# A change to a kernel

A Trainium2 kernel in raw Bass. Each change is traced through the code before it is run; then its result is given, and at the end why.

## The inputs

From the reference program:

~~~python
D_MODEL = 1024
BATCH = 1
SEQ = 512
DEPTH = 2
GRID_W = 64
CTX_LEN = 256
EPS = 1e-6
FOURIER_HEADS = 4
FOURIER_HEAD_DIM = D_MODEL // 8
FOURIER_WIDTH = FOURIER_HEADS * FOURIER_HEAD_DIM
HEAD_DIM = 64
N_Q_HEADS = (D_MODEL // 2) // HEAD_DIM
N_KV_HEADS = 2
GQA_GROUP = N_Q_HEADS // N_KV_HEADS
ATTN_WIDTH = N_Q_HEADS * HEAD_DIM
KV_WIDTH = N_KV_HEADS * HEAD_DIM
Q_END = FOURIER_WIDTH + ATTN_WIDTH
IN_WIDTH = Q_END + 2 * KV_WIDTH
MIX_WIDTH = FOURIER_WIDTH + ATTN_WIDTH
WINDOW = 128
BLOCK = 128
ROPE_THETA = 10000.0
POOL_WINDOWS = (2, 4, 8, 16)
POOL_GROUP = D_MODEL // len(POOL_WINDOWS)
FFN_HIDDEN = ((-(-8 * D_MODEL // 3)) + 255) // 256 * 256
N_EVEN = (DEPTH + 1) // 2
N_ODD = DEPTH // 2
DEPTH_2 = 1
MEM_LEN = 256
NSA_HEADS = 8
NSA_KV_HEADS = 2
NSA_GROUP = NSA_HEADS // NSA_KV_HEADS
SB_HEADS = 8
MIX_WIDTH_2 = (NSA_HEADS + SB_HEADS) * HEAD_DIM
CMP_LEN = 32
CMP_STRIDE = 16
CMP_HIDDEN = 256
SEL_BLOCK = 64
SEL_TOPK = 16
WINDOW_2 = 512
Q_BLOCK = 128
def setup_inputs(seed=0):
    out = dict(first_inputs(seed))
    for name, value in second_inputs(seed + 1).items():
        if name != "x":
            out[name + "_2"] = value
    return out
def setup_inputs(seed=0):
    import zlib
    import numpy as np
    out = dict(_drawn_inputs(seed))
    spreads = {}
    factors = {'ctx': 3.263,
     'norm_mix_g': 3.261,
     'attn_sink': 64.0,
     'nsa_q_norm_2': 8.0,
     'nsa_kc_norm_2': 8.0,
     'nsa_ks_norm_2': 8.0,
     'nsa_kw_norm_2': 8.0,
     'cmp_pos_k_2': 8.0,
     'cmp_pos_v_2': 3.285,
     'mem_x_norm_2': 8.0,
     'mem_kv_norm_2': 8.0,
     'mem_q_norm_2': 8.0,
     'mem_k_norm_2': 8.0,
     'ffn2_norm_2': 3.237}
    for name, (base, spread) in spreads.items():
        noise = np.random.default_rng([zlib.crc32(name.encode()), seed]).standard_normal(out[name].shape)
        drawn = base * np.exp(spread * noise) if base else spread * noise
        out[name] = __import__('jax').numpy.asarray(drawn.astype(out[name].dtype))
    for name, factor in factors.items():
        out[name] = (out[name] * factor).astype(out[name].dtype)
    return out
~~~

## The kernel

This version passes the check below. Parts that the changes do not touch are left out, as marked.

~~~python
from contextlib import ExitStack
import numpy as np
import concourse.bass as bass
from concourse import mybir
ALU = mybir.AluOpType
ACT = mybir.ActivationFunctionType
AXX = mybir.AxisListType.X
F32 = mybir.dt.float32
F32R = mybir.dt.float32r
BF16 = mybir.dt.bfloat16
I32 = mybir.dt.int32
P = 128
T = 512
# ... lines 14 to 19 left out
SLOT = 2048
NEG = -1e30
EPS = 1e-6
# ... lines 23 to 31 left out
CST = {"ident": 0, "ones": 128, "bd": 256, "eps": 384, "one": 385, "freq": 386, "valid": 387, "zero": 388, "half": 389, "pick": 390}
NCST = 394
# ... lines 34 to 50 left out
    def up(self, *keys):
        return self._raise(1, keys)
# ... lines 53 to 58 left out
        self.kind, self.src, self.tag = kind, src, tag
# ... lines 60 to 65 left out
        src = A["ada_w"][layer, k * 256:(k + 1) * 256, j * 1024:(j + 1) * 1024]
# ... lines 67 to 120 left out
def program(nc, A, out, tables):
    ctx = ExitStack()
    with ctx:
        def signal(name):
            return Signal(ctx.enter_context(nc.semaphore(name)), tables.setdefault(name, {}))
        MM, ST, SC, PT, AO = (signal(n) for n in ("pe_product", "pe_statistic", "pe_scores", "pe_turned", "pe_attended"))
        WHI, AX, AE, EX, AF = (signal(n) for n in ("act_weight_hi", "act_split", "act_copied", "act_exp", "act_function"))
        WLO, VX, VE, VS, VA, VF = (signal(n) for n in ("dve_weight_lo", "dve_split", "dve_copied", "dve_softmax",
                                                       "dve_modulation", "dve_result"))
# ... lines 130 to 133 left out
        LAND = {n: signal("landed_" + n) for n in ("consts", "mem", "x", "ctx", "masks", "b1", "kTs", "kcTs", "band", "b2", "w2c",
                                                   "sel", "pos", "ksT", "kwT", "out")}
        def sb(name, shape, dt=F32, stack=ctx):
            return stack.enter_context(nc.sbuf_tensor(name, shape, dt))
# ... lines 138 to 140 left out
        pb = [ps[:, i * 512:(i + 1) * 512] for i in range(8)]
# ... lines 142 to 146 left out
        raw = [sbr(f"raw{i}", [P, SLOT]) for i in range(2)]
        acc = sbr("acc", [P, 1024])
        vec = sbr("vec", [P, NVEC])
        cst = sbr("cst", [P, NCST])
# ... lines 151 to 157 left out
        tmp = [sbr(f"tmp{i}", [P, 512]) for i in range(4)]
        ssum = sbr("ssum", [P, 512])
        sm = sbr("sm", [P, 2, 16])
        hs = sbr("hs", [P, 6, 8])
# ... lines 162 to 167 left out
        part = ExitStack()
# ... lines 169 to 175 left out
        part = ExitStack()
# ... lines 177 to 208 left out
        q2 = sb("q2", [P, 4, T], F32, second)
        ksT = sb("ksT", [P, 2, T], F32, second)
        kwT = sb("kwT", [P, 2, T], F32, second)
# ... lines 212 to 214 left out
        rcol = sb("rcol", [P, 4], F32, second)
        qsT = sb("qsT", [P, 4, T], F32, second)
        ksbT = sb("ksbT", [P, 4, T], F32, second)
        vsb = sb("vsb", [P, 4, T], F32, second)
        kcC = sb("kcC", [P, 2 * NCMP], F32, second)
        vcC = sb("vcC", [32, 256], F32, second)
        hid = sb("hid", [P, 2, 2 * NCMP], F32, second)
        part = ExitStack()
        kcr = sb("kcr", [P, 2, T], F32, part)
        kb = sb("kb", [P, 16, 2 * NCMP], F32, part)
        kbh = sb("kbh", [P, 16, 2 * NCMP], F32R, part)
        kbl = sb("kbl", [P, 16, 2 * NCMP], F32R, part)
# ... lines 227 to 232 stand in the diff
        pt2 = sb("pt2", [P, 2, 4 * T], F32, part)
        part.close()
        second.close()
        part = ExitStack()
        qm = sb("qm", [P, 2, T], F32, part)
        pr3 = sb("pr3", [P, 2, 4, LC], F32, part)
        pt3 = sb("pt3", [P, 2, 2 * T], F32, part)
        oh = sb("oh", [P, 2, T], F32R, part)
# ... lines 241 to 245 left out
        gq8, eh = cf[:, 0:1], hs[:, 5, 0:4]
# ... lines 247 to 249 left out
        ident = cst[:, 0:128]
        def v_(name, c=0, w=1):
            return vec[:, VEC[name][0] + c:VEC[name][0] + c + w]
        def k_(name):
            return cst[:, CST[name]:CST[name] + 1]
# ... lines 255 to 265 left out
        before = {c: chunks[i - 1] for i, c in enumerate(chunks) if i}
# ... lines 267 to 274 left out
        def act_weights(e, u):
            while at["act"] < len(worder) and worder[at["act"]] <= u:
# ... lines 277 to 281 left out
                e.copy(wh[k % 2][:, 0:n], raw[i % 2][:, 0:n]).then_inc(*WHI.up(i))
# ... lines 283 to 288 left out
        def pool_unit(e, i):
            layer, j, k = units[i].tag
            e.wait_ge(*RAW[i % 2][i])
            for kk in range(2):
                w = raw[i % 2][:, kk * 1024:(kk + 1) * 1024]
                col = sc[:, 2 * k + kk, 0:1]
                if 2 * k + kk == 0:
                    e.wait_ge(*MM[("ada", *before[layer, j])])
                    e.tensor_scalar(acc[:, :], w, col, None, ALU.mult).then_inc(*GA.up((i, kk)))
                else:
                    e.tensor_scalar(w, w, col, None, ALU.mult).then_inc(*GA.up(("row", i, kk)))
                    e.wait_ge(*GA["row", i, kk])
                    e.tensor_tensor(acc[:, :], acc[:, :], w, ALU.add).then_inc(
                        *GA.up((i, kk), *([i, ("sum", layer, j, k)] if kk else [])))
        def dve_units(e, u):
            while at["dve"] <= u:
# ... lines 305 to 308 left out
                r = raw[i % 2]
# ... lines 310 to 313 left out
                elif units[i].kind == "ada":
                    layer, j, k = units[i].tag
                    e.wait_ge(*RAW[i % 2][i])
                    for kk in range(2):
                        w = r[:, kk * 1024:(kk + 1) * 1024]
                        col = sc[:, 2 * k + kk, 0:1]
                        if 2 * k + kk == 0:
# ... lines 321 to 323 left out
                            e.tensor_scalar(acc[:, :], w, col, None, ALU.mult).then_inc(*VA.up((i, kk)))
                        else:
                            e.wait_ge(*(VA[i, 0] if kk else rows_summed(max(p for p in range(i) if units[p].kind == "ada"), 1)))
                            e.scalar_tensor_tensor(out=acc[:, :], in0=w, scalar=col, in1=acc[:, :], op0=ALU.mult,
                                                   op1=ALU.add).then_inc(*VA.up((i, kk), *([i, ("sum", layer, j, k)] if kk else [])))
        def dve_quarter(e, i, q):
# ... lines 330 to 333 left out
            m = e.tensor_tensor(wl[s][:, c], raw[i % 2][:, c], wh[s][:, c].bitcast(F32), ALU.subtract)
# ... lines 335 to 364 left out
        def pe_modulation(e, layer, j, bank=7):
# ... lines 366 to 371 left out
        def dve_modulation(e, layer, j, bank=7):
# ... lines 373 to 375 left out
            e.tensor_tensor(ada[layer][:, j * 8:j * 8 + 8], pb[bank][:, 256:512:32], v_("ab1" if layer else "ab0", j * 8, 8),
                            ALU.add).then_inc(*VA.up(("m", layer, j)))
# ... lines 378 to 392 left out
        def pe_proj(e, bank, u, col, src_h, src_l, stage=None, nk=NC, k0=0, start=True, stop=True, n=T, kw=0):
# ... lines 394 to 419 left out
        def pe_sums(e, key, src, heads, n, at=0):
# ... lines 421 to 424 left out
            m.then_inc(*ST.up(("sums", key)))
        def act_root(e, key, i, heads, n, mean, at=0):
            nb = (n + P - 1) // P
            w = P if nb > 1 else n
            e.wait_ge(*ST["sums", key])
            e.activation(hs[0:w, i, 0:nb * heads], pb[7][0:w, at:at + nb * heads], ACT.Sqrt,
                         bias=cst[0:w, CST["eps"]:CST["eps"] + 1], scale=1.0 / mean).then_inc(*AF.up(("root", key)))
        def dve_token_term(e, stage):
            e.wait_ge(*(AF["root", stage] if stage == 3 else ST["sums", stage]))
            e.tensor_scalar(eh, pb[7][:, 0:4], EPS / D, EPS * EPS, ALU.mult, ALU.add).then_inc(*VF.up(("token term", stage)))
        def dve_head_mean(e, key, i, stage):
            e.wait_ge(*ST["sums", key])
            e.wait_ge(*VF["token term", stage])
            e.scalar_tensor_tensor(out=hs[:, i, :].rearrange("p (b h) -> p b h", h=2),
                                   in0=pb[7][:, 8 * i:8 * i + 8].rearrange("p (b h) -> p b h", h=2), scalar=1.0 / 64,
                                   in1=eh.unsqueeze(2).broadcast_to([P, 4, 2]), op0=ALU.mult, op1=ALU.add).then_inc(
                                       *VF.up(("mean", key)))
        def act_head_root(e, key, i):
            e.wait_ge(*VF["mean", key])
            e.activation(hs[:, i, :], hs[:, i, :], ACT.Sqrt).then_inc(*AF.up(("root", key)))
        def act_head_in(e, key, bank, dst, sq):
            e.wait_ge(*MM["in2", key])
            e.activation(tmp[sq][:, :], pb[bank], ACT.Square).then_inc(*AF.up(("square", key)))
            e.copy(dst, pb[bank]).then_inc(*AE.up(("raw", key)))
        def dve_inverse(e, key, i, heads, n):
            nb = (n + P - 1) // P
            w = P if nb > 1 else n
            h = hs[0:w, i, 0:nb * heads]
            e.wait_ge(*AF["root", key])
            e.reciprocal(h, h).then_inc(*VF.up(("inverse", key)))
        def pe_spread(e, key, i, heads, n, bank, o=0):
# ... lines 456 to 462 left out
            m.then_inc(*ST.up(("spread", key)))
        def act_squares(e, key, src, n, ready, tmp_free, ssum_free):
            e.wait_ge(*ready)
            for c in range(NC):
                if c == 0:
                    if ssum_free:
                        e.wait_ge(*ssum_free)
                    e.activation(ssum[:, 0:n], src[:, c, 0:n], ACT.Square).then_inc(*AF.up(("square", key, c)))
                else:
                    if c > 2:
                        e.wait_ge(*VF["square", key, c - 2])
                    elif tmp_free:
                        e.wait_ge(*tmp_free)
                    e.activation(tmp[2 + c % 2][:, 0:n], src[:, c, 0:n], ACT.Square).then_inc(*AF.up(("square", key, c)))
        def dve_squares(e, key, n):
            for c in range(1, NC):
                e.wait_ge(*AF["square", key, c])
                if c > 1:
                    e.wait_ge(*VF["square", key, c - 1])
                e.tensor_tensor(ssum[:, 0:n], ssum[:, 0:n], tmp[2 + c % 2][:, 0:n], ALU.add).then_inc(*VF.up(("square", key, c)))
# ... lines 483 to 490 left out
        def dve_norm(e, key, src, n, factor, shift, dh, dl, bank):
            def scaled(c):
                if c > 2:
                    e.wait_ge(*VX[key, c - 3])
                e.scalar_tensor_tensor(out=tmp[c % 3][:, 0:n], in0=src[:, c, 0:n], scalar=factor(c), in1=pb[bank][:, 0:n],
                                       op0=ALU.mult, op1=ALU.mult).then_inc(*VF.up(("scaled", key, c)))
            e.wait_ge(*ST["spread", key])
# ... lines 498 to 510 left out
        def dve_factors(e, o, g, src, j, key):
            e.scalar_tensor_tensor(out=cf[:, o:o + 8], in0=src[:, j * 8:j * 8 + 8], scalar=1.0, in1=v_(g, 0, 8), op0=ALU.add,
                                   op1=ALU.mult).then_inc(*VF.up(("factors", key)))
        def dve_head_scaled(e, key, src, gain, n, bank=6):
            e.wait_ge(*ST["spread", key])
            e.scalar_tensor_tensor(out=src, in0=src, scalar=gain, in1=pb[bank][:, 0:n], op0=ALU.mult,
                                   op1=ALU.mult).then_inc(*VF.up(("normed", key)))
        def pe_head_spread(e, key, i, n, bank=6):
            e.wait_ge(*VF["inverse", key])
            pe_spread(e, key, i, 2, n, bank)
        def pe_rope(e, key, rot, src, n=T, bank=5):
            e.matmul(pb[bank][:, 0:n], rot, src, start=True, stop=True).then_inc(*ST.up(("rot", key)))
        def dve_rope(e, key, i, src, cos, sin, scale, n=T, bank=5):
            e.wait_ge(*ST["rot", key])
            e.scalar_tensor_tensor(out=tmp[i][:, 0:n], in0=pb[bank][:, 0:n], scalar=scale, in1=sin, op0=ALU.mult,
                                   op1=ALU.mult).then_inc(*VF.up(("rotated", key)))
            e.scalar_tensor_tensor(out=src, in0=src, scalar=scale, in1=cos, op0=ALU.mult, op1=ALU.mult).then_inc(
                *VF.up(("rope a", key)))
            e.wait_ge(*VF["rope a", key])
            e.tensor_tensor(src, src, tmp[i][:, 0:n], ALU.add).then_inc(*VF.up(("rope", key)))
# ... lines 531 to 559 left out
        def dve_max(e, J):
            for g in range(J.heads):
# ... lines 562 to 565 left out
                else:
                    e.tensor_reduce(m, ps[:, o:o + J.width], AXX, ALU.max).then_inc(*VS.up((J.name, "raw max", J.n, g)))
                    e.wait_ge(*VS[J.name, "raw max", J.n, g])
                    e.tensor_scalar(m, m, J.sink[:, g:g + 1], -1.0, ALU.max, ALU.mult).then_inc(
# ... lines 570 to 581 left out
        def dve_scale(e, J):
            nh = J.heads
            rs, es = sm[:, J.par, 4:4 + nh], sm[:, J.par, 8:8 + nh]
            if J.sink is not None:
                e.wait_ge(*EX[J.name, "sink", J.n, nh - 1])
                e.tensor_tensor(rs, rs, es, ALU.add).then_inc(*VS.up((J.name, "sum", J.n)))
# ... lines 588 to 590 left out
            e.reciprocal(rs, rs).then_inc(*VS.up((J.name, "inverse", J.n)))
            e.wait_ge(*VS[J.name, "inverse", J.n])
            if J.gate is not None:
                e.tensor_tensor(rs, rs, J.gate, ALU.mult).then_inc(*VS.up((J.name, "gated", J.n)))
# ... lines 595 to 668 left out
                e.tensor_tensor(ssum[:, :], ssum[:, :], tmp[2 + c % 2][:, :], ALU.add).then_inc(*VF.up(("square", stage, c)))
        def act_split_x(e, key, c, gain, dh=xh):
            e.activation(dh[:, c, :], xT[:, c, :], ACT.Identity, scale=gain).then_inc(*AX.up((key, c)))
        def dve_split_x(e, key, c, gain, dh=xh, dl=xl):
# ... lines 673 to 897 left out
            e.tensor_tensor(x[:, :, 0:256], x[:, :, 0:256], x[:, :, 256:512], ALU.add).then_inc(*VF.up(("sums", n)))
# ... lines 899 to 1123 left out
        GATE_BANK, GATE_COPY = (5, 4), (tmp[3], ssum)
# ... lines 1125 to 1154 left out
        def pe_first_gates(e, f):
# ... lines 1156 to 1176 left out
            m.then_inc(*ST.up(("turned", "shift", f)))
            e.wait_ge(*VF["inverse", stage])
            pe_spread(e, stage, 1, 1, T, 6)
            pe_proj(e, GATE_BANK[1], u, P, *gained[f]).then_inc(*MM.up((f, 1), ("w", u)))
        def pe_pool_sums(e):
# ... lines 1182 to 1184 left out
            m.then_inc(*ST.up(("sums", "pool")))
# ... lines 1186 to 1190 left out
        def dve_shifted(e, f):
            e.wait_ge(*ST["turned", "shift", f])
# ... lines 1193 to 1195 left out
        def pe_ffn(e, f, stage):
            for g in range(NF // 2):
# ... lines 1198 to 1201 left out
                elif g == 0:
# ... lines 1203 to 1206 left out
                    if f == 4:
                        e.wait_ge(*VF["square", "memory", 7])
# ... lines 1209 to 1217 left out
                for cc in range(2):
# ... lines 1219 to 1226 left out
                    if i == 0 and f == 4:
                        e.wait_ge(*VF["inverse", "memory"])
# ... lines 1229 to 1295 left out
        def dve_gate(e, f, i):
# ... lines 1297 to 1302 left out
            src, roots = (GATE_COPY[i][:, :], pb[6]) if f < 3 else (pb[i % 2], rsx)
            e.tensor_tensor(tmp[i % 2][:, :], src, roots, ALU.mult).then_inc(*VF.up(("gate", f, i)))
        def dve_ffn(e, f, coef, each):
            for g in range(NF // 2):
# ... lines 1307 to 1320 left out
                if g == 0 and f == 4:
                    e.wait_ge(*ST["spread", "memory"])
                    e.tensor_copy(rsx, pb[6]).then_inc(*VF.up("roots"))
                    e.wait_ge(*VF["roots"])
# ... lines 1325 to 1327 left out
                for cc in range(2):
# ... lines 1329 to 1335 left out
                    e.tensor_tensor(t, pb[2 + cc], t, ALU.mult).then_inc(*VF.up(("up", f, i)))
# ... lines 1337 to 1360 left out
        def pool_gates(e, f):
            for i in range(NF):
                t = tmp[i % 2][:, :]
                e.wait_ge(*AF["gate", f, i])
                e.tensor_tensor(t, t, rsx, ALU.mult).then_inc(*GP.up(("gate", f, i)))
# ... lines 1366 to 1410 left out
        def pe_pool(e):
# ... lines 1412 to 1417 left out
            e.wait_ge(*VF["square", 1, 7])
# ... lines 1419 to 1429 left out
        def act_pool_square(e, c):
# ... lines 1431 to 1433 left out
            if 2 < c < 6:
                e.wait_ge(*GP["square", "pool", c - 2])
            dst = ssum if c == 0 else tmp[2 + c % 2] if c < 6 else tmp[c - 6]
            e.activation(dst[:, :], xT[:, c, :], ACT.Square).then_inc(*AF.up(("square", "pool", c)))
# ... lines 1438 to 1448 left out
        def dve_pool(e):
            def put(g):
                e.wait_ge(*MM["pool", "mixed", g])
                for b in range(4):
                    m = e.scalar_tensor_tensor(out=mixed[:, b, g * 256:(g + 1) * 256],
                                               in0=pb[ZB[g][b // 2]][:, (b % 2) * 256:(b % 2 + 1) * 256],
                                               scalar=hs[:, 0, b:b + 1], in1=acc[:, g * 256:(g + 1) * 256], op0=ALU.mult,
                                               op1=ALU.add)
                m.then_inc(*VE.up(("pool", g)))
            e.tensor_tensor(cf[:, 40:48], ada[1][:, 16:24], v_("pscale", 0, 8), ALU.mult).then_inc(*VF.up("pool gains"))
            dve_inverse(e, 1, 0, 1, T)
            e.wait_ge(*AE["pool", "shift", 1])
            e.wait_ge(*VF["inverse", 1])
# ... lines 1462 to 1477 left out
        def pool_squares(e, stage, parts, n=NC - 1):
            for c in range(1, n):
                e.wait_ge(*AF["square", stage, c])
                if c > 1:
                    e.wait_ge(*GP["square", stage, c - 1])
                e.tensor_tensor(ssum[:, :], ssum[:, :], parts[c % 2], ALU.add).then_inc(*GP.up(("square", stage, c)))
        def act_both(e, c):
# ... lines 1485 to 1488 left out
            e.activation(dst, xT[:, c, :], ACT.Square, scale=v_("fin", c)).then_inc(*AF.up(("ss2", c)))
            act_split_x(e, "n3", c, cf[:, c:c + 1])
        def dve_both(e, c):
            if c:
# ... lines 1493 to 1495 left out
                e.tensor_tensor(ss2, ss2, tmp[c % 2][:, :], ALU.add).then_inc(*VF.up(("ss2", c)))
            dve_split_x(e, "n3", c, cf[:, c:c + 1])
        def pe_both_sums(e):
            e.wait_ge(*VF["square", 2, 7])
# ... lines 1500 to 1502 left out
            m.then_inc(*ST.up("both sums"))
        def act_both_root(e):
            h, h2 = hs[:, 2, 0:4], hs[:, 2, 4:8]
            e.wait_ge(*ST["both sums"])
            e.activation(h, pb[7][:, 0:4], ACT.Sqrt, bias=k_("eps"), scale=1.0 / D).then_inc(*AF.up("root first"))
            e.wait_ge(*VF["second mean"])
            e.activation(h2, h2, ACT.Sqrt, bias=k_("eps")).then_inc(*AF.up("root second"))
        def dve_both_inverse(e):
            h, h2 = hs[:, 2, 0:4], hs[:, 2, 4:8]
            e.wait_ge(*AF["root first"])
            e.reciprocal(h, h).then_inc(*VF.up("inverse first"))
            e.wait_ge(*VF["inverse first"])
            e.scalar_tensor_tensor(out=h2, in0=pb[7][:, 4:8], scalar=1.0 / D, in1=h, op0=ALU.mult, op1=ALU.mult).then_inc(
                *VF.up("second half mean"))
            e.wait_ge(*VF["second half mean"])
            e.tensor_tensor(h2, h2, h, ALU.mult).then_inc(*VF.up("second mean"))
            e.wait_ge(*AF["root second"])
            e.reciprocal(h2, h2).then_inc(*VF.up("inverse second"))
            e.wait_ge(*VF["inverse second"])
            e.tensor_tensor(h2, h2, h, ALU.mult).then_inc(*VF.up("inverse both"))
        def pe_both_spread(e):
            e.wait_ge(*VF["inverse both"])
            pe_spread(e, "second", 2, 1, T, 6, o=4)
            pe_spread(e, "first", 2, 1, T, 5)
        def dve_both_spread(e):
            e.wait_ge(*ST["spread", "second"])
            e.tensor_copy(rsx, pb[6]).then_inc(*VF.up("both roots"))
            e.wait_ge(*ST["spread", "first"])
            for c in range(NC):
                e.scalar_tensor_tensor(out=xT[:, c, :], in0=xT[:, c, :], scalar=v_("fin", c), in1=pb[5], op0=ALU.mult,
                                       op1=ALU.mult).then_inc(*VF.up(("final", c)))
            e.wait_ge(*VF["both roots"])
        def pe_head_sums(e, key, sq, at, free, n=T):
# ... lines 1536 to 1541 stand in the diff
        def pe_cmp(e, z, k):
            u = of["cmp", z, k]
            hi, lo = halves(u)
            e.wait_ge(*WLO[u])
            if k == 0:
                e.wait_ge(*VX["blocks", z])
            for kk in range(8):
                m = mm3(e, pb[3][0:2 * NCMP, 0:256], kbh[:, 8 * k + kk, :], kbl[:, 8 * k + kk, :], hi[:, kk, :], lo[:, kk, :],
                        k == 0 and kk == 0, k == 1 and kk == 7)
            m.then_inc(*MM.up(("w", u), *([("cmp", z)] if k else [])))
        def pe_cmp_turn(e, z):
            e.wait_ge(*AF["gelu", z])
            for f in range(2):
                m = e.transpose(pb[3][:, f * 64:f * 64 + 2 * NCMP], hidt[0:2 * NCMP, f * P:(f + 1) * P],
                                cst[0:2 * NCMP, 0:2 * NCMP])
            m.then_inc(*ST.up(("turned", "hid", z)))
        def pe_w_in(e):
            u = of["q2", 0]
            e.wait_ge(*WLO[u])
            e.wait_ge(*VF[3, "residual", 5])
            pe_proj2(e, (0, 1), u, xh, xl, "n4", [("in2", "q0"), ("in2", "q1")])
            e.wait_ge(*VF["square", 3, 7])
            pe_sums(e, 3, ssum, 1, T)
# ... lines 1565 to 1576 stand in the diff
                for b in range(4):
                    m = e.matmul(pb[bank][:, b * P:(b + 1) * P], sel[rows33, b * P:(b + 1) * P], src, start=True, stop=True)
                m.then_inc(*ST.up(("angles", z)))
            u = of["q2", 2]
# ... lines 1581 to 1597 stand in the diff
            u = of["ks"]
            e.wait_ge(*WLO[u])
            e.wait_ge(*VF["compressed", 0])
            pe_proj(e, 0, u, 0, xh, xl).then_inc(*MM.up(("in2", "ks")))
# ... lines 1602 to 1625 stand in the diff
                m = mm3(e, pb[0][0:24, :], hi[:, k, P:P + 24], lo[:, k, P:P + 24], xh[:, k, :], xl[:, k, :], k == 0, k == NC - 1)
            m.then_inc(*MM.up(("in2", "gates"), ("w", u)))
            e.wait_ge(*AE["raw", "kw"])
            e.wait_ge(*AE["hid", 0])
            e.wait_ge(*LAND["w2c"]["w2c"])
            for f in range(2):
                m = e.matmul(pb[1][:, 0:2 * NCMP], w2c[:, 0, f, :], hid[:, f, :], start=f == 0, stop=f == 1)
            m.then_inc(*MM.up(("in2", "kc")))
            e.wait_ge(*VE["scaled", "vw"])
            e.wait_ge(*AE["values", "vs"])
            pe_values(e, "vw", tmp[0], T, 4)
            pe_cmp(e, 1, 0)
            e.wait_ge(*VF["rotated", "ks"])
            pe_rope2(e, "kw", kwT[:, 0, :])
            n = 2 * NCMP
            for s, name in enumerate(("sq", "sk")):
                for y in range(2):
                    u = of[name, y]
                    sides = name == "sq" and y == 1
                    if not sides:
                        e.wait_ge(*WLO[u])
                    for cc in range(2):
# ... lines 1648 to 1650 left out
                        if name == "sq" and c == 0:
                            e.wait_ge(*VE["scaled", "gates"])
                        elif name == "sq" and c == 1:
# ... lines 1654 to 1656 left out
                        else:
                            e.wait_ge(*VE["sq", 2 + c])
                        pe_proj(e, cc, u, cc * P, xh, xl).then_inc(*MM.up(("in2", name, c), *([("w", u)] if cc else [])))
                        if name == "sq" and c == 0:
                            pe_head_sums(e, "kc", 0, 0, VF["mean", "kw"], n)
                        elif name == "sq" and c == 1:
                            for b in range(4):
                                m = e.transpose(pb[2][:, b * 24:(b + 1) * 24], tmp[1][0:24, b * P:(b + 1) * P], cst[0:24, 0:24])
                            m.then_inc(*ST.up(("turned", "gates")))
                            e.wait_ge(*VF["normed", "kw"])
                            pe_head_spread(e, "kc", 3, n)
                        elif name == "sq" and c == 2:
                            pe_cmp_turn(e, 1)
                            e.wait_ge(*VF["rotated", "kw"])
                            for j in range(2):
                                pe_rope2(e, ("kc", j), kcC[:, j * NCMP:(j + 1) * NCMP], NCMP, "kc", 5 + 2 * j)
                    if name == "sq" and y == 0:
                        pe_cmp(e, 1, 1)
                    elif name == "sq":
# ... lines 1676 to 1683 left out
            for tb in range(4):
                e.wait_ge(*(AF["sigmoid"], AE["hid", 1], AE["values", "vw"], AE["sv", (0, 0)])[tb])
# ... lines 1686 to 1697 left out
        def act_late_values(e, tb):
            e.wait_ge(*MM["sv", 1, tb])
            e.activation(vsb[:, tb, 256:512], late_values(tb), ACT.Identity, scale=rcol[:, tb:tb + 1]).then_inc(
# ... lines 1701 to 1709 left out
        def act_hid(e, z):
            e.wait_ge(*ST["turned", "hid", z])
            if z:
                e.wait_ge(*MM["in2", "kc"])
            e.copy(hid[:, :, :], pb[3][:, 0:128].rearrange("p (f n) -> p f n", f=2)[:, :, 0:2 * NCMP]).then_inc(
                *AE.up(("hid", z)))
        def act_w_in(e):
            n = 2 * NCMP
            act_ahead(e, of["q2", 0])
            act_head_in(e, "q0", 0, q2[:, 0, :], 0)
            act_head_in(e, "q1", 1, q2[:, 1, :], 1)
# ... lines 1721 to 1745 stand in the diff
            act_hid(e, 0)
            act_ahead(e, of["cmp", 1, 0])
            e.wait_ge(*MM["in2", "kc"])
            e.copy(kcC[:, :], pb[1][:, 0:n]).then_inc(*AE.up("kc"))
            e.wait_ge(*AE["kc"])
            e.wait_ge(*ST["turned", "vw"])
            e.activation(tmp[0][:, 0:n], kcC[:, :], ACT.Square).then_inc(*AF.up(("square", "kc")))
            act_values(e, "vw", pb[4], T, v2w)
            act_ahead(e, of["sq", 0])
            act_root(e, "kc", 3, 2, n, 64)
            e.wait_ge(*ST["turned", "gates"])
            e.activation(gts[:, :, :], pb[2][:, 0:96].rearrange("p (a b) -> p a b", a=4), ACT.Sigmoid).then_inc(*AF.up("sigmoid"))
            act_weight_sides(e, of["sq", 1])
            act_gelu(e, 1)
            act_ahead(e, of["sq", 1])
# ... lines 1761 to 1766 left out
            for tb in range(4):
                e.wait_ge(*MM["sv", 0, tb])
                e.activation(vsb[:, tb, 0:256], pb[2 + tb % 3][:, 0:256], ACT.Identity,
                             scale=rcol[:, tb:tb + 1]).then_inc(*AE.up(("sv", (0, tb))))
# ... lines 1771 to 1773 left out
        def dve_angles(e):
# ... lines 1775 to 1780 left out
            pi = float(np.float32(3.1415925))
# ... lines 1782 to 1784 left out
            step(e.tensor_scalar(ang, ang, cst[rows33, CST["freq"]:CST["freq"] + 1], None, ALU.mult))
            for parts in turns():
                last()
                step(e.tensor_scalar(ni, ang, float(parts[0]), None, ALU.mult))
                last()
                step(e.tensor_copy(nf, ni))
                for p in parts[1:]:
                    last()
                    step(e.scalar_tensor_tensor(out=ang, in0=nf, scalar=-float(p), in1=ang, op0=ALU.mult, op1=ALU.add))
# ... lines 1794 to 1796 left out
            step(e.tensor_scalar(nf, ang, float(np.pi / 2), None, ALU.add))
            last()
            step(e.tensor_scalar(an[rows33, 3, :], nf, pi, float(-2 * np.pi), ALU.is_gt, ALU.mult))
            last()
            step(e.tensor_tensor(nf, nf, an[rows33, 3, :], ALU.add))
            last()
            e.tensor_scalar(nf, nf, pi, -pi, ALU.min, ALU.max).then_inc(*VF.up("angles"))
        def dve_compressed(e, z, key):
            e.wait_ge(*MM["in2", key])
            e.tensor_tensor(kcr[:, z, :], pb[z], rsm[:, :], ALU.mult).then_inc(*VF.up(("compressed", z)))
        def dve_blocks(e, z):
            e.wait_ge(*VF["compressed", z])
            for j in range(2):
                rows = slice(j * 64, (j + 1) * 64)
                for par in range(2):
                    for half in range(2):
# ... lines 1813 to 1816 left out
                        m = e.tensor_tensor(dst, src[:, par], pe, ALU.add)
# ... lines 1818 to 1823 left out
        def dve_stick_in(e, name, c):
            e.wait_ge(*MM["in2", name, c])
            if name == "sq":
                e.scalar_tensor_tensor(out=qsT[:, c, :], in0=pb[c % 2], scalar=0.125, in1=rsm[:, :], op0=ALU.mult,
                                       op1=ALU.mult).then_inc(*VE.up((name, c)))
            else:
                e.tensor_tensor(ksbT[:, c, :], pb[c % 2], rsm[:, :], ALU.mult).then_inc(*VE.up((name, c)))
        def dve_scaled(e, key, dst, src, factor, free):
            e.wait_ge(*MM["in2", key])
            e.wait_ge(*free)
            e.tensor_tensor(dst, src, factor, ALU.mult).then_inc(*VE.up(("scaled", key)))
        def dve_w_in(e):
# ... lines 1836 to 1866 stand in the diff
            dve_rope(e, "q1", 3, q2[:, 1, :], C2, S2, 0.125, bank=4)
# ... lines 1868 to 1887 stand in the diff
            dve_ahead(e, of["sq", 0])
            dve_inverse(e, "kc", 3, 2, n)
            dve_stick_in(e, "sq", 0)
            dve_head_scaled(e, "kc", kcC[:, :], v_("gkc"), n)
            dve_stick_in(e, "sq", 1)
            dve_weight_sides(e, of["sq", 1])
            dve_ahead(e, of["sq", 1])
            for j in range(2):
                dve_rope(e, ("kc", j), 2 + j, kcC[:, j * NCMP:(j + 1) * NCMP], C2[:, 31:T:16], S2[:, 31:T:16], 1.0, NCMP, 5 + 2 * j)
            dve_stick_in(e, "sq", 2)
            dve_stick_in(e, "sq", 3)
# ... lines 1899 to 1904 left out
        def pool_positions(e):
            e.wait_ge(*ST["both sums"])
# ... lines 1907 to 1911 left out
        def pool_w_in(e):
# ... lines 1913 to 1915 left out
            e.wait_ge(*ST["angles", 1])
# ... lines 1917 to 1920 left out
            for key, dst in (("ks", ksT), ("kw", kwT)):
# ... lines 1922 to 1924 left out
        def nsa_jobs():
            jobs, k = [], 0
            for i in range(4):
                for j in range(2):
                    for br in range(3):
                        def scores(g, i=i, j=j, br=br):
                            h = 4 * j + g
                            r = slice((h % 2) * 64, (h % 2) * 64 + 64)
                            q = q2[r, h // 2, i * P:(i + 1) * P]
                            if br == 0:
                                return [(q, kcC[r, j * NCMP:(j + 1) * NCMP], 0, NCMP)]
                            kk = (ksT if br == 1 else kwT)[r, 0 if h % 2 == j else 1, :]
# ... lines 1937 to 1996 left out
        def act_stick_logs(e, n):
            e.wait_ge(*EX["abs", n])
            e.activation(ze[n % 2], ze[n % 2], ACT.Exp, scale=-1.0).then_inc(*EX.up(("small", n)))
            e.wait_ge(*EX["small", n])
            e.activation(ze[n % 2], ze[n % 2], ACT.Ln, bias=k_("one")).then_inc(*EX.up(("log", n)))
        def dve_stick_logs(e, n):
# ... lines 2003 to 2010 left out
            e.scalar_tensor_tensor(out=zs[par], in0=stick_scores(n), scalar=0.0, in1=ze[par], op0=ALU.max, op1=ALU.add).then_inc(
# ... lines 2012 to 2016 left out
            if i == 3:
                e.tensor_tensor(u[:, :, P:2 * P], z[:, :, 2 * P:3 * P], z[:, :, 3 * P:4 * P], ALU.add).then_inc(
                    *VS.up(("stick", "later", n)))
                e.wait_ge(*VS["stick", "later", n])
                e.tensor_tensor(u[:, :, 0:P], z[:, :, P:2 * P], u[:, :, P:2 * P], ALU.add).then_inc(*VS.up(*last))
            else:
                e.tensor_tensor(u[:, :, 0:P], z[:, :, 2 * P:3 * P], z[:, :, 3 * P:4 * P], ALU.add).then_inc(*VS.up(*last))
        def pe_stick_sums(e, n):
            par = n % 2
            e.wait_ge(*VS["stick", "sums", n])
# ... lines 2027 to 2081 left out
        def pe_second_attention(e):
            e.wait_ge(*LAND["ksT"]["ksT"])
            e.wait_ge(*LAND["kwT"]["kwT"])
# ... lines 2085 to 2173 left out
        def pe_memory(e):
# ... lines 2175 to 2177 left out
            e.wait_ge(*VF["square", "out2", 7])
# ... lines 2179 to 2181 left out
            pe_proj(e, 3, u, P, nh, nl, nk=4, k0=4, kw=4, start=False).then_inc(*MM.up(("in2", "qm1"), ("w", u)))
# ... lines 2183 to 2185 left out
            e.wait_ge(*VF["normed", "qm0"])
# ... lines 2187 to 2214 left out
        def act_memory(e):
# ... lines 2216 to 2232 left out
            for c in range(NC):
# ... lines 2234 to 2237 left out
                if c > 2:
                    e.wait_ge(*GP["square", "memory", c - 2])
                dst = tmp[2 + c % 2] if c else ssum
                e.activation(dst[:, :], xT[:, c, :], ACT.Square).then_inc(*AF.up(("square", "memory", c)))
        def dve_memory(e):
            e.tensor_scalar(gq8, v_("gmq"), 0.125, None, ALU.mult).then_inc(*VF.up("gain"))
# ... lines 2244 to 2247 left out
            e.wait_ge(*AE["raw", "qm0"])
# ... lines 2249 to 2275 left out
            e.tensor_tensor(ssum[:, :], ssum[:, :], tmp[3][:, :], ALU.add).then_inc(*VF.up(("square", "memory", 7)))
# ... lines 2277 to 2379 left out
def constants():
    f = np.float32
    r = np.arange(P)
    cst = np.zeros((P, NCST), f)
# ... lines 2384 to 2391 left out
    cst[:32, CST["freq"]] = np.tile(freq, 4)
# ... lines 2393 to 2482 left out
~~~

## The check

Each version is built for the chip and then run in the instruction-level simulator with its race detector on. The run must end, and the outputs must be finite and agree with the reference within bounds. A version can fail by a data race, a semaphore race, a deadlock, NaN or inf, wrong values, a read of memory that it has not written, or a refusal by the build. The simulator fills memory that was never written with NaN and refuses most reads of bytes that still belong to an earlier tile.

## Change 1, to the kernel above

~~~diff
--- before.py
+++ after.py
@@ -227,6 +227,7 @@
         rsm = sb("rsm", [P, T], F32, part)
         sel = sb("sel", [P, T], F32, part)
         hidt = sb("hidt", [P, 256], F32, part)
+        eht = sb("eht", [P, T], F32, part)
         part.close()
         part = ExitStack()
         pr2 = sb("pr2", [P, 2, 4, T], F32, part)
@@ -1536,6 +1537,24 @@
             e.wait_ge(*free)
             e.wait_ge(*AF["square", key])
             pe_sums(e, key, tmp[sq], 2, n, at)
+        def pe_head_totals(e, key, sq, bank):
+            e.wait_ge(*AF["square", key])
+            e.matmul(pb[bank], cst[:, CST["bd"]:CST["bd"] + P], tmp[sq][:, :], start=True, stop=True).then_inc(
+                *ST.up(("sums", key)))
+        def dve_head_totals(e, key, sq, bank):
+            e.wait_ge(*ST["sums", key])
+            e.scalar_tensor_tensor(out=tmp[sq][:, :], in0=pb[bank], scalar=1.0 / 64, in1=eht[:, :], op0=ALU.mult,
+                                   op1=ALU.add).then_inc(*VF.up(("mean", key)))
+        def act_head_totals(e, key, sq):
+            e.wait_ge(*VF["mean", key])
+            e.activation(tmp[sq][:, :], tmp[sq][:, :], ACT.Sqrt).then_inc(*AF.up(("root", key)))
+        def dve_head_factors(e, key, sq, src, gain):
+            e.wait_ge(*AF["root", key])
+            e.reciprocal(tmp[sq][:, :], tmp[sq][:, :]).then_inc(*VF.up(("inverse", key)))
+            e.wait_ge(*VF["inverse", key])
+            e.wait_ge(*AE["raw", key])
+            e.scalar_tensor_tensor(out=src, in0=src, scalar=gain, in1=tmp[sq][:, :], op0=ALU.mult, op1=ALU.mult).then_inc(
+                *VF.up(("normed", key)))
         def pe_rope2(e, key, src, n=T, normed=None, bank=5):
             e.wait_ge(*VF["normed", normed or key])
             pe_rope(e, key, b2("rot"), src, n, bank)
@@ -1565,12 +1584,9 @@
             u = of["q2", 1]
             e.wait_ge(*WLO[u])
             pe_proj(e, 2, u, 0, xh, xl).then_inc(*MM.up(("in2", "q2")))
-            pe_head_sums(e, "q0", 0, 8, VF["token term", 3])
-            pe_head_sums(e, "q1", 1, 16, VF["token term", 3])
             pe_proj(e, 3, u, P, xh, xl).then_inc(*MM.up(("in2", "q3"), ("w", u)))
-            e.wait_ge(*VF["inverse", 3])
+            e.wait_ge(*AF["root", 3])
             pe_spread(e, 3, 0, 1, T, 6)
-            pe_head_sums(e, "q2", 2, 24, VF["mean", "q1"])
             e.wait_ge(*LAND["sel"]["sel"])
             for z, src, bank in ((0, ang, 4), (1, nf, 5)):
                 e.wait_ge(*AF["sin", z])
@@ -1581,17 +1597,16 @@
             e.wait_ge(*WLO[u])
             e.wait_ge(*AE["raw", "q0"])
             pe_proj(e, 0, u, 0, xh, xl).then_inc(*MM.up(("in2", "kc raw")))
-            pe_head_sums(e, "q3", 3, 32, VF["mean", "q2"])
-            e.wait_ge(*VF["roots in"])
-            pe_head_spread(e, "q0", 1, T, 6)
+            e.wait_ge(*AF["token terms"])
+            pe_head_totals(e, "q0", 0, 6)
             e.wait_ge(*AE["angles", 0])
-            pe_head_spread(e, "q1", 2, T, 4)
+            pe_head_totals(e, "q1", 1, 4)
             e.wait_ge(*AE["raw", "q1"])
             pe_proj(e, 1, u, P, xh, xl).then_inc(*MM.up(("in2", "vc raw"), ("w", u)))
             e.wait_ge(*AE["angles", 1])
-            pe_head_spread(e, "q2", 3, T, 5)
+            pe_head_totals(e, "q2", 2, 5)
             e.wait_ge(*AE["raw", "q2"])
-            pe_head_spread(e, "q3", 4, T, 2)
+            pe_head_totals(e, "q3", 3, 2)
             e.wait_ge(*LAND["b2"]["b2"])
             pe_rope2(e, "q0", q2[:, 0, :], bank=6)
             pe_rope2(e, "q1", q2[:, 1, :], bank=4)
@@ -1602,24 +1617,24 @@
             pe_rope2(e, "q2", q2[:, 2, :], bank=5)
             pe_rope2(e, "q3", q2[:, 3, :], bank=7)
             pe_proj(e, 2, u, P, xh, xl).then_inc(*MM.up(("in2", "vs"), ("w", u)))
-            pe_head_sums(e, "ks", 0, 8, VF["rotated", "q3"])
+            e.wait_ge(*VF["rotated", "q3"])
+            pe_head_totals(e, "ks", 0, 6)
             e.wait_ge(*AE["raw", "q3"])
             pe_cmp(e, 0, 0)
             e.wait_ge(*VE["scaled", "vs"])
             pe_values(e, "vs", tmp[1], T, 4)
-            pe_head_spread(e, "ks", 1, T, 6)
             u = of["kw"]
             e.wait_ge(*WLO[u])
             e.wait_ge(*VF["compressed", 1])
             pe_proj(e, 1, u, 0, xh, xl).then_inc(*MM.up(("in2", "kw"), ("w", u)))
             pe_rope2(e, "ks", ksT[:, 0, :])
             pe_cmp(e, 0, 1)
-            pe_head_sums(e, "kw", 1, 16, VF["mean", "ks"])
+            e.wait_ge(*VF["mean", "ks"])
+            pe_head_totals(e, "kw", 1, 6)
             u = of["vw"]
             e.wait_ge(*WLO[u])
             pe_proj(e, 2, u, 0, xh, xl).then_inc(*MM.up(("in2", "vw")))
             pe_cmp_turn(e, 0)
-            pe_head_spread(e, "kw", 2, T, 6)
             e.wait_ge(*AE["raw", "ks"])
             hi, lo = halves(u)
             for k in range(NC):
@@ -1721,25 +1736,27 @@
             act_root(e, 3, 0, 1, T, D)
             act_ahead(e, of["q2", 1])
             act_head_in(e, "q2", 2, q2[:, 2, :], 2)
-            act_head_root(e, "q0", 1)
-            act_head_root(e, "q1", 2)
+            e.wait_ge(*VF["roots in"])
+            e.activation(eht[:, :], pb[6], ACT.Square, scale=float(np.sqrt(EPS))).then_inc(*AF.up("token terms"))
             act_head_in(e, "q3", 3, q2[:, 3, :], 3)
-            act_head_root(e, "q2", 3)
             for z, dst, bank in ((0, S2, 4), (1, C2, 5)):
                 e.wait_ge(*ST["angles", z])
                 e.copy(dst[:, :], pb[bank]).then_inc(*AE.up(("angles", z)))
             act_ahead(e, of["q2", 2])
-            act_head_root(e, "q3", 4)
+            for c in range(4):
+                act_head_totals(e, f"q{c}", c)
             act_blocks(e, 0)
             act_ahead(e, of["ks"])
+            e.wait_ge(*VF["normed", "q0"])
             act_head_in(e, "ks", 0, ksT[:, 0, :], 0)
-            act_head_root(e, "ks", 1)
+            act_head_totals(e, "ks", 0)
             act_ahead(e, of["cmp", 0, 0])
             act_values(e, "vs", pb[4], T, v2s)
             act_ahead(e, of["kw"])
+            e.wait_ge(*VF["normed", "q1"])
             act_head_in(e, "kw", 1, kwT[:, 0, :], 1)
             act_ahead(e, of["cmp", 0, 1])
-            act_head_root(e, "kw", 2)
+            act_head_totals(e, "kw", 1)
             act_blocks(e, 1)
             act_gelu(e, 0)
             act_ahead(e, of["vw"])
@@ -1836,31 +1853,23 @@
             n = 2 * NCMP
             gq = v_("gq")
             dve_ahead(e, of["q2", 0])
-            dve_token_term(e, 3)
-            dve_inverse(e, 3, 0, 1, T)
-            e.wait_ge(*VF["inverse", 3])
-            e.tensor_copy(rcol[:, :], hs[:, 0, 0:4]).then_inc(*VF.up("root columns"))
             dve_ahead(e, of["q2", 1])
-            e.wait_ge(*ST["sums", "q1"])
-            for c in range(2):
-                dve_head_mean(e, f"q{c}", 1 + c, 3)
-            for c in range(2):
-                dve_inverse(e, f"q{c}", 1 + c, 2, T)
             e.wait_ge(*ST["spread", 3])
-            e.tensor_copy(rsm[:, :], pb[6]).then_inc(*VF.up("roots in"))
-            dve_head_mean(e, "q2", 3, 3)
-            dve_inverse(e, "q2", 3, 2, T)
+            e.reciprocal(rsm[:, :], pb[6]).then_inc(*VF.up("roots in"))
+            e.reciprocal(rcol[:, :], hs[:, 0, 0:4]).then_inc(*VF.up("root columns"))
             dve_ahead(e, of["q2", 2])
             dve_compressed(e, 0, "kc raw")
-            dve_head_mean(e, "q3", 4, 3)
-            dve_head_scaled(e, "q0", q2[:, 0, :], gq, T, 6)
-            dve_inverse(e, "q3", 4, 2, T)
-            dve_head_scaled(e, "q1", q2[:, 1, :], gq, T, 4)
+            dve_head_totals(e, "q0", 0, 6)
+            dve_head_totals(e, "q1", 1, 4)
             dve_blocks(e, 0)
+            for c in range(2):
+                dve_head_factors(e, f"q{c}", c, q2[:, c, :], gq)
             dve_compressed(e, 1, "vc raw")
+            dve_head_totals(e, "q2", 2, 5)
+            dve_head_totals(e, "q3", 3, 2)
+            for c in range(2, 4):
+                dve_head_factors(e, f"q{c}", c, q2[:, c, :], gq)
             dve_blocks_low(e, 0)
-            dve_head_scaled(e, "q2", q2[:, 2, :], gq, T, 5)
-            dve_head_scaled(e, "q3", q2[:, 3, :], gq, T, 2)
             e.wait_ge(*AE["angles", 1])
             dve_rope(e, "q0", 2, q2[:, 0, :], C2, S2, 0.125, bank=6)
             dve_ahead(e, of["ks"])
@@ -1868,20 +1877,18 @@
             dve_rope(e, "q2", 2, q2[:, 2, :], C2, S2, 0.125, bank=5)
             dve_rope(e, "q3", 3, q2[:, 3, :], C2, S2, 0.125, bank=7)
             dve_scaled(e, "vs", tmp[1][:, :], pb[2], rsm[:, :], ST["sums", "q1"])
-            dve_head_mean(e, "ks", 1, 3)
-            dve_inverse(e, "ks", 1, 2, T)
+            dve_head_totals(e, "ks", 0, 6)
             dve_ahead(e, of["cmp", 0, 0])
-            dve_head_scaled(e, "ks", ksT[:, 0, :], v_("gks"), T)
+            dve_head_factors(e, "ks", 0, ksT[:, 0, :], v_("gks"))
             dve_ahead(e, of["kw"])
             dve_blocks(e, 1)
             dve_ahead(e, of["cmp", 0, 1])
             dve_rope(e, "ks", 2, ksT[:, 0, :], C2, S2, 1.0)
-            dve_head_mean(e, "kw", 2, 3)
-            dve_inverse(e, "kw", 2, 2, T)
+            dve_head_totals(e, "kw", 1, 6)
             dve_blocks_low(e, 1)
             dve_ahead(e, of["vw"])
             dve_scaled(e, "vw", tmp[0][:, :], pb[2], rsm[:, :], ST["sums", "ks"])
-            dve_head_scaled(e, "kw", kwT[:, 0, :], v_("gkw"), T)
+            dve_head_factors(e, "kw", 1, kwT[:, 0, :], v_("gkw"))
             dve_scaled(e, "gates", tmp[1][0:24, :], pb[0][0:24, :], rsm[0:24, :], ST["sums", "kw"])
             dve_ahead(e, of["cmp", 1, 0])
             dve_rope(e, "kw", 3, kwT[:, 0, :], C2, S2, 1.0)
~~~

### Trace

**Step 1. The hunks in order.**
1. `eht` [P, T] F32 is added at the end of the part that holds `rsm`, `sel`, `hidt`: 2 KiB per partition.
2. Four helpers are added. PE sums each head's rows through `bd` into a bank, DVE forms mean plus `eht` in `tmp[sq]`, ACT takes the root in place, DVE inverts in place and scales `src`.
3. PE loses `pe_head_sums` for q0 to q2. `pe_spread(e, 3, ...)` into bank 6 now waits on `AF["root", 3]`.
4. PE puts q0 to q3 totals in banks 6, 4, 5, 2 and waits on `AF["token terms"]`.
5. PE puts ks and kw totals in bank 6; two spreads go.
6. ACT writes `eht` from bank 6 and takes roots on `tmp`; it gains waits on `normed` q0 and q1.
7. DVE writes `rsm` and `rcol` by reciprocal, then totals and factors in a new order.
8. DVE does the same for ks and kw.

**Step 2. Arithmetic.** `act_root(e, 3, 0, 1, T, D)` leaves r = sqrt(s/D + EPS) in `hs[:, 0, 0:4]`. Bank 6 now holds r spread over the partitions, so `rsm` = 1/r, as the old copy of the inverse gave. `eht` = (sqrt(EPS)·r)² = EPS·s/D + EPS², exactly the removed `eh`. The totals matmul gives, per column, the sum over k of bd[k,m]·tmp[k,n]. If `bd` is the block of ones per 64 rows that its name says, this is the head sum already spread over that head's rows. Its fill lies in left-out lines. Columns 256 to 383 are its 128, since `eps` is at 384. Then sqrt, reciprocal and `gain` reproduce the old product.

**Step 3. Legality.** `reciprocal(rsm, pb[6])` has one PSUM input on VectorE. `scalar_tensor_tensor` takes bank and `eht`, again a single PSUM input. ACT reads bank 6 and writes SBUF. The matmul has 512 fp32 columns, one bank, start and stop both set. All operands span 128 partitions from 0.

**Step 4. Bank 6.** Could ACT and DVE meet in it? The Trainium skill's PSUM page makes even two reads a collision. DVE's read raises `roots in`; ACT executes `e.wait_ge(*VF["roots in"])` before its Square; PE executes `e.wait_ge(*AF["token terms"])` before q0's totals. The rope of q0 rewrites bank 6 after `normed` q0, behind DVE's read. The ks totals follow `rotated` q3, later on DVE than the q0 rope read. The kw totals follow `VF["mean", "ks"]`, the read itself. The kc spread follows `normed` kw. Each turn has its wait.

**Step 5. Banks 4, 5, 2, 7.** q1 in bank 4 follows `AE["angles", 0]`, q2 in bank 5 follows `AE["angles", 1]`, q3 in bank 2 follows `AE["raw", "q2"]`, which ACT raises after both of its reads there. The ropes follow the matching `normed`. The vs product in bank 2 stands after the rope of q3, so after `normed` q3 and DVE's read. Bank 7 now holds only stage 3 sums until the q3 rope; its reader is the root, which PE awaited. The kc sums in bank 7 wait on `mean` kw, later than the DVE read of the q3 rope.

**Step 6. tmp buffers.** Squares for q0 to q3 sit in tmp 0 to 3 and now live until `factors`. Is one overwritten early?
- tmp[2], tmp[3]: first rewritten by `dve_rope` q0 and q1, on DVE after all four factors.
- tmp[0]: ACT's ks square waits on `VF["normed", "q0"]`; DVE's scaled vw comes after factors ks.
- tmp[1]: scaled vs comes after factors q1 on DVE. PE reads it in `pe_values`, then issues the kw product; ACT's kw square waits on that product, and matmuls complete in program order. Scaled gates comes after factors kw.

Within one buffer the chain is square, `ST sums`, `VF mean`, `AF root`, `VF inverse`, `normed`, with a wait at every link.

**Step 7. Same-engine read after write on `rsm`.** The vector page says the DRAIN does not make that safe. Formerly means and inverses stood between the write and `dve_compressed(e, 0, "kc raw")`. Now only `rcol` and `dve_ahead(e, of["q2", 2])` do, and compressed waits only on the product. Is it ordered? ACT reaches `act_ahead(e, of["q2", 2])` only after its `roots in` wait. DVE's `dve_ahead` of the same unit needs the high parts ACT makes there, through WHI. That holds whether the helper prepares the unit or the one after it, as long as both engines use the same rule. The helper bodies are left out, so this rests on the pairing. In the first reading PE's `WLO[u]` for kc raw also carries the order.

**Step 8. `eht` and `rcol` readers.** `eht` is written by ACT; DVE's first read follows `ST["sums", "q0"]`, raised after PE waited on `token terms`. No later writer of `eht` appears before kw. `rcol` reads `hs` after `ST["spread", 3]`, itself behind the root; its key `root columns` is kept.

**Step 9. Deadlock, by walking the queues.** PE: q2, q3 products, root 3, spread, angles, kc raw. ACT, between q2 and q3, waits on `roots in`, which DVE raises after the spread; PE needs no ACT work on q3 for that. ACT then copies angles, prepares weights, and waits on mean q0. DVE gives it after kc raw; PE has token terms and the square. Mean q1 needs `angles` 0, already done. Mean q2 needs DVE past blocks 0, factors q0 and q1 (roots already given) and compressed 1, whose product waits on `raw` q1. `dve_blocks_low(e, 0)` comes after mean q3, so ACT can pass to `act_blocks`. For ks: DVE's ahead gives weights, the product runs, ACT squares, PE totals after rotated q3, DVE mean, ACT root, then cmp weights. For kw: DVE runs blocks 1, ahead cmp, rope ks, then totals; PE's cmp (0,1) needs nothing of DVE after that ahead; ACT waits in root kw until then. No cycle.

**Step 10. Removed keys.** `inverse` 3, `token term` 3 and the q0 to q3, ks and kw spreads vanish. The printed waits on them went with the hunks. `dve_token_term` and `dve_head_mean` stay for other stages. Unseen lines might wait on them, which cannot be settled here. `mean` kw and `normed` kw, awaited later, are still raised.

**Step 11. Space.** Growth is 2 KiB in one part; the next part's `pr2` and `pt2` alone take 16 KiB each. The total cannot be formed.

**Step 12. Weighing.** No fault is found. The riskiest new access is `rsm` in `dve_compressed` 0, closed by ACT's `roots in` wait ahead of `act_ahead(e, of["q2", 2])`. Residual doubt lies in `bd`'s fill, the ahead helpers and space. The forecast is a pass.

Verdict before the run: it passes the check (chance of passing: 83 in 100).

### Result

The version failed with a data race.

~~~text
RaceCondition: Single-core race (core 0)
WRITE(tmp1) without proper synchronization with prior op READ(tmp1) which is DVE instruction #918, but this WRITE is only synchronized with DVE instructions through #917.
Prior Instruction I-4904 : DVE TensorScalarPtr wait:S[act_copied]>=65 out=[dt.float32@kwT_set:[[1024, 128], [1, 512]]] in=[dt.float32@kwT_set:[[1024, 128], [1, 512]], dt.float32@vec_set+203:[[278, 128], [1, 1]], dt.float32@tmp1_set:[[512, 128], [1, 512]]] op0=AluOpType.mult reverse0=False op1=AluOpType.mult reverse1=False apply_transpose=False is_tensor_scalar_addr=False is_scalar_tensor_tensor=True is_tensor_tensor_scan=False negate_second_output=False  update:S[dve_result]++1
Current Instruction I-4907 : DVE TensorTensor wait:S[pe_statistic]>=59 out=[dt.float32@tmp1_set:[[512, 24], [1, 512]]] in=[dt.float32@ps_set:[[4096, 24], [1, 512]], dt.float32@rsm_set:[[512, 24], [1, 512]]] op=AluOpType.mult  update:S[dve_copied]++1
~~~

## Trying a fix

DVE instruction #918, I-4904, is the last operation of `dve_head_factors(e, "kw", 1, ...)`: it reads tmp1, scales `kwT` and raises `("normed", "kw")`. I-4907 is the next `dve_scaled`, for `gates`, which writes rows 0 to 23 of tmp1. It waits on `MM["in2", "gates"]` and `ST["sums", "kw"]`; both leave `normed` kw unordered, so DVE is known finished only through #917, the reciprocal. The change's new factors line put a tmp1 read there; formerly the factor came from bank 6. The write needs a wait on `normed` kw. It belongs in the gates call, where it replaces a wait that the kw mean already made. The q2, q3 and ks reads have later VF waits before their tmp is rewritten; q1's is covered through `rotated` waits.

~~~diff
--- before.py
+++ after.py
@@ -1890,5 +1890,5 @@
             dve_scaled(e, "vw", tmp[0][:, :], pb[2], rsm[:, :], ST["sums", "ks"])
             dve_head_factors(e, "kw", 1, kwT[:, 0, :], v_("gkw"))
-            dve_scaled(e, "gates", tmp[1][0:24, :], pb[0][0:24, :], rsm[0:24, :], ST["sums", "kw"])
+            dve_scaled(e, "gates", tmp[1][0:24, :], pb[0][0:24, :], rsm[0:24, :], VF["normed", "kw"])
             dve_ahead(e, of["cmp", 1, 0])
             dve_rope(e, "kw", 3, kwT[:, 0, :], C2, S2, 1.0)
~~~

The new wait makes the gates write follow the completed read of tmp1. PE's older read of tmp1 stays ordered, since `dve_head_totals` for kw already waited on `ST["sums", "kw"]` before the root, the inverse and `normed`. DVE raises the awaited count itself, just before, so no cycle arises, and space is unchanged. What remains is a fault that this race hid: `bd`'s fill, or left-out readers of `rcol` or `eht`'s bytes. A pass is likely. Chance of passing: 86 in 100.

The patched version passed the check.

The run confirms that waiting on `VF["normed", "kw"]` removes the race and uncovers no other fault; it was not run on a chip. The patch cures the fault and gives up none of the change's parts. The gates write now also waits for the kw scaling. The first try says q1 is covered "through `rotated` waits"; the printed cover is DVE's own `VF` waits, first `inverse` q2.

## Why change 1 failed

The message's rule: a DVE write needs a completion wait or an explicit drain covering an earlier DVE read of the same bytes; program order does not count. Before the change `tmp[1]`'s last reader was PE's sums matmul, so `ST["sums", "kw"]` was the right wait. The Trainium skill's vector page measures stale data for a same-engine read after a write; this is a write after a read, and harm on a chip is not settled.

The trace in hindsight. Step 6 visited the place and closed it wrongly: "Scaled gates comes after factors kw." Issue order on DVE was taken as completion order, although step 7 raised the question of same-engine order for `rsm`, there for a read after a write. Step 6's chain ends at `normed`, and the link from there to the next writer on DVE was never checked.

The same argument was given for the other DVE writes of these buffers, which are safe for a different reason. A later wait on the in-order `VF` count covers the read: `inverse` q2 covers factors q1, `inverse` q3 covers factors q2, the `rope a` wait in the rope of q0 covers factors q3, and the one in the rope of ks covers factors ks before vw. PE's `pe_rope2` waits, placed ahead of the vs and vw products, also cover q1 and ks. Step 12 therefore ranked the wrong access as riskiest.

To carry over. When a change moves the last read of a scratch buffer to another engine or a later instruction, recheck the unchanged wait of every next writer, also on the same engine. Ask whether the writer is ordered, by a wait on its own engine or through another engine's, behind that read's increment, that of a later compute instruction of the reader's engine or an explicit drain there, or, on one engine, by the explicit drain alone.
